# A change to a kernel

A Trainium2 kernel in raw Bass. Each change is traced through the code before it is run; then its result is given, and at the end why.

## The inputs

From the reference program:

~~~python
D_MODEL = 2048
BATCH = 1
SEQ = 256
DEPTH = 1
CHUNK = 64
D_MIX = D_MODEL
D_A = D_MIX // 2
D_B = D_MIX // 4
D_C = D_MIX - D_A - D_B
CONV_A = 3
GMLP_BLOCK = 128
HEADS_B = 4
HEAD_DIM_B = D_B // HEADS_B
CONV_C = 31
D_IN = 3 * D_A + 2 * D_B + 2 * D_C
N_EXPERTS = 32
N_GROUPS = 8
EXPERTS_PER_GROUP = N_EXPERTS // N_GROUPS
TOP_K = 2
D_EXPERT = D_MODEL // 4
MOE_BLOCK = 256
LN_EPS = 1e-5
DEEPNORM_ALPHA = (2 * DEPTH) ** 0.25
DEEPNORM_BETA = (8 * DEPTH) ** -0.25
kernel_name = "hybrid_conv_gmlp_conformer_grouped_moe_deepnorm"
_drawn_inputs = setup_inputs
def setup_inputs(seed: int = 0) -> dict:
    key = jax.random.key(seed)
    ks = jax.random.split(key, 24)
    L, D, E, F = DEPTH, D_MODEL, N_EXPERTS, D_EXPERT
    nrm = lambda k, shape, scale: jax.random.normal(k, shape, jnp.float32) * scale
    return {
        "x": nrm(ks[0], (BATCH, SEQ, D), 1.0),
        "ln_in_g": 1.0 + nrm(ks[1], (D,), 0.02),
        "ln_in_b": nrm(ks[2], (D,), 0.02),
        "w_in": nrm(ks[3], (L, D, D_IN), D ** -0.5),
        "conv_a": nrm(ks[4], (L, CONV_A, D_A), CONV_A ** -0.5),
        "gate_ws": nrm(ks[5], (L, HEADS_B, GMLP_BLOCK, GMLP_BLOCK), GMLP_BLOCK ** -0.5),
        "gate_bs": 1.0 + nrm(ks[6], (L, HEADS_B, GMLP_BLOCK), 0.1),
        "ln_v_g": 1.0 + nrm(ks[7], (L, D_B), 0.02),
        "ln_v_b": nrm(ks[8], (L, D_B), 0.02),
        "conv_c": nrm(ks[9], (L, CONV_C, D_C), CONV_C ** -0.5),
        "conv_c_b": nrm(ks[10], (L, D_C), 0.02),
        "ln_c_g": 1.0 + nrm(ks[11], (L, D_C), 0.02),
        "ln_c_b": nrm(ks[12], (L, D_C), 0.02),
        "w_out": nrm(ks[13], (L, D_MIX, D), DEEPNORM_BETA * D_MIX ** -0.5),
        "ln1_g": 1.0 + nrm(ks[14], (L, D), 0.02),
        "ln1_b": nrm(ks[15], (L, D), 0.02),
        "w_router": nrm(ks[16], (D, E), D ** -0.5),
        "b_router": nrm(ks[17], (E,), 0.01),
        "w1": nrm(ks[18], (L, E, D, F), D ** -0.5),
        "w3": nrm(ks[19], (L, E, D, F), D ** -0.5),
        "w2": nrm(ks[20], (L, E, F, D), DEEPNORM_BETA * F ** -0.5),
        "ln2_g": 1.0 + nrm(ks[21], (L, D), 0.02),
        "ln2_b": nrm(ks[22], (L, D), 0.02),
    }
def setup_inputs(seed=0):
    import zlib
    import numpy as np
    out = dict(_drawn_inputs(seed))
    spreads = {}
    factors = {'ln_v_g': 8.0,
     'ln_v_b': 14.447,
     'conv_c_b': 3.38,
     'ln_c_g': 13.762,
     'ln_c_b': 8.0,
     'ln2_g': 7.641,
     'ln2_b': 7.818}
    for name, (base, spread) in spreads.items():
        noise = np.random.default_rng([zlib.crc32(name.encode()), seed]).standard_normal(out[name].shape)
        drawn = base * np.exp(spread * noise) if base else spread * noise
        out[name] = __import__('jax').numpy.asarray(drawn.astype(out[name].dtype))
    for name, factor in factors.items():
        out[name] = (out[name] * factor).astype(out[name].dtype)
    return out
~~~

## The kernel

This version passes the check below. Parts that the changes do not touch are left out, as marked.

~~~python
from contextlib import ExitStack
import concourse.bass as bass
from concourse import mybir
P = 128
F32 = mybir.dt.float32
F32R = mybir.dt.float32r
I32 = mybir.dt.int32
ALU = mybir.AluOpType
ACT = mybir.ActivationFunctionType
AX_X = mybir.AxisListType.X
EPS = 1e-5
ALPHA = 2.0 ** 0.25
FAR = 1e30
def hybrid_layer(nc, x, ln_in_g, ln_in_b, w_in, conv_a, gate_ws, gate_bs, ln_v_g, ln_v_b,
                 conv_c, conv_c_b, ln_c_g, ln_c_b, w_out, ln1_g, ln1_b, w_router, b_router,
                 w1, w3, w2, ln2_g, ln2_b, out):
    _, SEQ, D = x.shape
    TT = SEQ // P
    KT = D // P
    TAPS_A, D_A = conv_a.shape[1:]
    TAPS_C, D_C = conv_c.shape[1:]
# ... lines 22 to 27 left out
    CW = 512
    CT = CW // P
    NG, GE = 8, 4
    CAP = 64
    BLOCKS = SEQ // CAP
    PAIRS = E // 2
    NC = D // CW
    N_IN = w_in.shape[2] // CW
# ... lines 36 to 52 left out
    UNITS = KT // UNIT
    U_LEN = UNIT * CW
    UNIT_FLOATS = 2 * U_LEN
    assert UNIT_FLOATS == HALF * CW == TT * D
# ... lines 57 to 59 left out
    GROUPS = KT // 4
# ... lines 61 to 68 left out
    with ExitStack() as ctx:
        def sb(name, shape, dt=F32):
            return ctx.enter_context(nc.sbuf_tensor(name, shape, dt))
        def sem(name):
            return ctx.enter_context(nc.semaphore(name))
# ... lines 74 to 79 left out
        area_a = sb("area_a", [P, TT, D])
        area_b = sb("area_b", [P, TT, D])
        c_at = aligned()
        area_c = sb("area_c", [P, KT, SEQ])
        d_at = aligned()
        area_d = sb("area_d", [P, KT, SEQ])
        area_g = sb("area_g", [P, 2, D])
# ... lines 87 to 93 left out
        APART = (c_at - low_at) // (4 * SEQ)
        assert APART * 4 * SEQ == c_at - low_at
        in_both = nc.alloc_sbuf_tensor_at("in_both", [P, APART + KT, SEQ], F32R, offset=low_at)
        in_part = [in_both[:, APART:APART + KT, :], in_both[:, 0:KT, :]]
        assert raw_bytes + 4 * (U_LEN * SPLITS + KT * SEQ) <= 4 * 5 * UNIT_FLOATS
# ... lines 99 to 101 left out
        flat_a = area_a[:].rearrange("p t d -> p (t d)")
        flat_g = area_g[:].rearrange("p t d -> p (t d)")
        def quarter(flat, n):
            return flat[:, n * CT * SEQ:(n + 1) * CT * SEQ]
# ... lines 106 to 113 left out
        at = 0
        smalls = []
        for parts, width in ((CT, PAD_C + SEQ), (CT, PAD_A + SEQ), (1, CW), (CT, ROWS), (HEADS, BLK), (HEADS, BLK),
# ... lines 117 to 129 left out
        before = sb("before", [P, P])
# ... lines 131 to 137 left out
        rstd = sb("rstd", [P, TT, 4])
        v_stats = sb("v_stats", [P, TT, 6])
        c_rstd = sb("c_rstd", [P, 2, SEQ])
# ... lines 141 to 146 left out
        flat_d = area_d[:].rearrange("p k s -> p (k s)")
# ... lines 148 to 164 left out
            "p (t c) -> p t c", t=TT) for i in range(2))
        LAST_COLS = slice((NC - 1) * CW, NC * CW)
        scaled_row = c_rstd[:].rearrange("p r s -> p (r s)")
        gathered = area_c[:].rearrange("p k s -> p (k s)")[:, 0:KT * P].rearrange("p (k s) -> p k s", k=KT)
        hidden_t_2 = area_c[:].rearrange("p k s -> p (k s)")[:, KT * P:KT * P + CW].rearrange("p (f s) -> p f s", f=FT)
# ... lines 170 to 176 stand in the diff
        s_ln, ln_turned, ln_chan_ready = sem("ln_rows_loaded_small"), sem("ln_rows_turned"), sem("ln_chan_ready")
        h_cm_ready = [sem(f"h_channel_major_ready{i}") for i in range(2)]
        in_low_pool = sem("in_low_pool_ready")
        loaded = [sem(f"expert_half_loaded{i}") for i in range(PLACES)]
        second_rows = [sem(f"late_second_quarters_loaded{i}") for i in range(3)]
# ... lines 182 to 187 left out
        normed_pool = sem("last_input_half_normed")
        in_high, in_low = sem("in_high_ready"), sem("in_low_ready")
        consts = sem("consts_ready")
# ... lines 191 to 196 left out
        scale_ready, normed, stats_done = sem("norm_scale_ready"), sem("normed"), sem("stats_done")
# ... lines 198 to 220 left out
        last_normed, last_turned, last_scaled, last_back, last_out = (
            sem(f"last_columns_{name}") for name in ("normed", "turned", "scaled", "turned_back", "out"))
# ... lines 223 to 240 left out
        ln2_scale, ln2_shift = ln2_slot[:, 0:D], ln2_slot[:, D:2 * D]
        def quarter_of(m, r):
            if m == HELD[1]:
                return flat_a[:, r * D:(r + 1) * D]
            if m == HELD[0]:
                return (flat_d[:, 0:D], area_c[:].rearrange("p k s -> p (k s)")[:, KT * P:KT * P + D])[r]
            return slots[slot_of(m)][:, r * D:(r + 1) * D]
# ... lines 248 to 252 left out
        def wide_psum(n):
            banks = psum[:, WIDE[n]:WIDE[n] + CT, :]
            return banks[:, :, 0:SEQ], banks[:, :, SEQ:2 * SEQ]
        def channel_psum(n):
            return chunk_psum(n).rearrange("p b (c s) -> p (b c) s", s=SEQ)
        def spread(row):
            return row.partition_broadcast(P)
        def group_of(g, t):
            half, r = divmod(g, 2)
            rows_of = area_a[:, t, half * D // 2:(half + 1) * D // 2].rearrange("p (s k) -> p k s", s=P)
            return (area_b[:, t, g * CW:(g + 1) * CW].rearrange("p (k s) -> p k s", k=UNIT),
                    rows_of[:, r * UNIT:(r + 1) * UNIT])
        block = ctx.enter_context(nc.Block())
# ... lines 266 to 272 stand in the diff
                part, i = divmod(j, 2)
                return (w1, w3, w2)[part // 2][0, 2 * pair + i].rearrange("(h p r) d -> h p (r d)", h=2, p=P)[part % 2]
            def load_small():
                sp.dma_start(rows[0:TAPS_C, :], conv_c[0]).then_inc(s_small, 16)
                for r, src in enumerate((conv_c_b, ln_c_g, ln_c_b)):
# ... lines 278 to 292 left out
            def load_quarter(m, r):
                sp.dma_start(quarter_of(m, r), half_matrix(m % STEP_UNITS, m // STEP_UNITS)[:, r * D:(r + 1) * D]).then_inc(
# ... lines 295 to 330 left out
                    sp.wait_ge(y_ready, NC * it + NC)
            for freed, quarters in ((UNITS - 3, ((3, 0), (HELD[0], 0))), (UNITS - 2, ((3, 1), (6, 0), (6, 1))),
                                    (UNITS - 1, ((4, 0), (5, 0))), (UNITS, ((4, 1), (5, 1), (7, 0), (HELD[0], 1)))):
                sp.wait_ge(units_done, N_UNITS - UNITS + freed)
                for m, r in quarters:
# ... lines 336 to 342 stand in the diff
            N_HALVES = PAIRS * STEP_UNITS
            in_turn = [m for m in range(SPLIT_FILLS + PLACES) if m not in HELD]
            for i in range(PLACES, in_turn.index(SPLIT_FILLS), 2):
                held = in_turn[i - PLACES]
# ... lines 347 to 364 left out
            def load_pair(m, j, pair):
                for r in range(2):
                    for i in range(2):
                        sp.dma_start(quarter_of(m + i, r), half_matrix(j + i, pair)[:, r * D:(r + 1) * D]).then_inc(
# ... lines 369 to 387 left out
            def load_ln2_rows():
                for r, src in enumerate((ln2_g[0], ln2_b[0])):
                    sp.dma_start(ln2_slot[:, r * D:(r + 1) * D], spread(src)).then_inc(s_g2, 16)
# ... lines 391 to 407 left out
            for h in range(2):
                for t in range(TT):
# ... lines 410 to 412 left out
                    cols = slice(h * D // 2, (h + 1) * D // 2)
                    sp.dma_start(out[0, t * P:(t + 1) * P, cols], area_b[:, t, cols]).then_inc(s_out, 16)
            sp.wait_ge(s_out, 16 * 2 * TT)
        @block.gpsimd
        def _(pool):
            nc.gpsimd.memset(ones[:], 1.0).then_inc(consts, 1)
            nc.gpsimd.memset(mean_w[:], 1.0 / D_C).then_inc(consts, 1)
            pool.wait_ge(consts, 1)
            nc.gpsimd.affine_select(out=ident[:], in_=ones[:], compare_op=ALU.is_equal, fill=0.0, base=0,
                                    pattern=[[-1, P]], channel_multiplier=1).then_inc(consts, 1)
            nc.gpsimd.affine_select(out=before[:], in_=ones[:], compare_op=ALU.is_gt, fill=0.0, base=0,
                                    pattern=[[1, P]], channel_multiplier=-1).then_inc(consts, 1)
            nc.gpsimd.iota(slot_no[:], pattern=[[0, 2 * TT], [1, CAP]], base=1, channel_multiplier=0,
                           allow_small_or_imprecise_dtypes=True).then_inc(consts, 1)
            nc.gpsimd.iota(group_key[:], pattern=[[0, TT], [-1, NG]], base=NG, channel_multiplier=0,
                           allow_small_or_imprecise_dtypes=True).then_inc(consts, 1)
            nc.gpsimd.memset(glu[:, :, 0:PAD_C], 0.0).then_inc(consts, 1)
# ... lines 430 to 459 stand in the diff
                                          area_b[:, t, k * P:(k + 1) * P], ident[:])
                    mm.then_inc(extra_ready, 1)
            pe.wait_ge(s_ln, 16 * 2)
            pe.transpose(psum[:, 7, 0:2 * KT], ln_rows, ident[0:2 * KT, 0:2 * KT]).then_inc(ln_turned, 1)
            def keep_clock(n, bank):
# ... lines 465 to 476 stand in the diff
                return w_high[u % SPLITS], w_low[u % UNITS]
            def wide_channels(n, after):
                for q in range(UNITS):
                    high, low = unit(UNITS * n + q)
                    for k in range(UNIT):
                        kk = UNIT * q + k
                        for c in range(CT):
                            chan_cols = slice(c * P, (c + 1) * P)
# ... lines 485 to 488 left out
                            mm = pe.matmul(bank[:, 0:SEQ], low[:, k, chan_cols], in_part[0][:, kk, :], start=False,
# ... lines 490 to 493 left out
            def channels(n, after=()):
# ... lines 495 to 508 left out
                for q in range(UNITS):
                    if n == 0 and q == 0:
                        w = w_high[0], w_low[0]
                        pe.wait_ge(first_high, 1)
                        pe.wait_ge(first_low, 1)
                    else:
# ... lines 515 to 521 stand in the diff
                        if n == 0 and kk == UNIT // 2:
                            unit(0)
                        for c in range(CT):
                            for a, b in PRODUCTS:
                                mm = pe.matmul(o[:, c, :], w[a][:, k, c * P:(c + 1) * P], in_part[b][:, kk, :],
# ... lines 527 to 531 left out
            def tokens(n, after=()):
# ... lines 533 to 536 left out
                for q in range(UNITS):
                    w = unit(UNITS * n + q)
                    if n == N_IN:
                        pe.wait_ge(in_high, TT * KT // 4 + (1 if q == 0 else UNITS))
                        pe.wait_ge(in_low, GROUPS + (1 if q == 0 else UNITS))
# ... lines 542 to 545 left out
                    for k, t in order:
                        kk = UNIT * q + k
                        for a, b in PRODUCTS:
                            mm = pe.matmul(o[:, t, :], in_part[a][:, kk, t * P:(t + 1) * P], w[b][:, k, :],
# ... lines 550 to 568 left out
            tokens(2)
# ... lines 570 to 572 left out
            z = psum[:, 4:6, :].rearrange("p b (h s) -> p (b h) s", s=SEQ)
# ... lines 574 to 581 left out
            def mean_c():
                pe.wait_ge(drained[0], 3)
                pe.wait_ge(c_summed, 1)
                pe.matmul(psum[:, 6, 0:SEQ], mean_w[:], tile_sums[:, 0, 0:SEQ], start=True, stop=True).then_inc(c_mean, 1)
            def variance_c():
                pe.wait_ge(c_sq, 1)
                pe.matmul(psum[:, 7, 0:SEQ], mean_w[:], tile_sums[:, 2, 0:SEQ], start=True, stop=True).then_inc(c_var, 1)
# ... lines 589 to 593 left out
            def turn_sums(c):
# ... lines 595 to 600 left out
                for t in range(TT):
# ... lines 602 to 607 left out
                    for j in range(CT):
                        at = c * CW + j * P
                        mm = pe.transpose(psum[:, 6 + t, j * P:(j + 1) * P], area_a[:, t, at:at + P], ident[:])
                    mm.then_inc(r_turned, 1)
            def logits_part(c):
# ... lines 613 to 615 left out
                for j in range(CT):
                    mm = pe.matmul(psum[j * E:(j + 1) * E, 4, 0:SEQ], w_scaled[:, CT * c + j, :],
                                   area_d[:, CT * c + j, :], start=c == 0, stop=c == NC - 2, skip_group_check=True)
# ... lines 619 to 627 left out
            def logits_rest():
                for t in range(TT):
                    pe.wait_ge(r_kept, TT * (NC - 1) + t + 1)
                    for k in range(KT - CT, KT):
                        mm = pe.matmul(psum[:, 5, t * E:(t + 1) * E], area_d[:, k, t * P:(t + 1) * P],
# ... lines 633 to 643 left out
            tokens(N_IN)
            tokens(N_IN + 1, {1: [(turn_sums, 0)]})
            tokens(N_IN + 2, {1: [(turn_sums, 1)], 2: [(logits_part, 0)]})
            tokens(N_IN + 3, {0: [(logits_part, 1)], 1: [(turn_sums, 2)], 2: [(logits_part, 2)]})
# ... lines 648 to 650 left out
            keep_clock(7, 4)
# ... lines 652 to 657 left out
            def gather(it, b, g):
                for j in range(4):
                    for t in range(TT):
                        mm = pe.matmul(psum[:, 2 + g % 2, j * P:(j + 1) * P],
                                       area_b[:, t, (4 * g + j) * P:(4 * g + j + 1) * P],
# ... lines 663 to 675 left out
            def arrived_again(i2, n):
# ... lines 677 to 681 left out
                return [[slots[one % SLOTS][:, r * D:(r + 1) * D] for r in range(2)] for one in pair]
# ... lines 683 to 693 left out
            def combine_apart(it, c):
# ... lines 695 to 699 left out
                if last:
                    for t in range(TT):
                        pe.matmul(psum[:, 2 + t, :], ident[:], area_a[:, t, LAST_COLS], start=True, stop=False)
# ... lines 703 to 759 left out
            def hidden_rows(f, halves):
                w = [half[f % 2].rearrange("p (c d) -> p c d", c=NC) for half in halves]
# ... lines 762 to 789 left out
            def last_rows(f, c, halves, signal):
                pe.wait_ge(signal[f], 16 * 2)
                for i in range(2):
                    mm = pe.matmul(psum[i * CAP:(i + 1) * CAP, 4 + c, :], hidden_t_2[:, f, i * CAP:(i + 1) * CAP],
                                   halves[i], start=f == 0, stop=f == FT - 1)
# ... lines 795 to 798 left out
            def last_two_steps():
# ... lines 800 to 843 left out
                for f in range(FT):
                    if f == FT - 1:
                        combine_apart(b, 2)
                    last_rows(f, 3, [narrow[1][:, i, f, :] for i in range(2)], s_tail)
# ... lines 848 to 854 stand in the diff
            last_two_steps()
            pe.wait_ge(flag_ready, 1)
            more = pe.value_load(overflow[0:1, 0:1], min_val=0, max_val=1)
            with pe.If(more > 0):
# ... lines 859 to 878 left out
                pe.wait_ge(last_scaled, t + 1)
                turn_columns(last_nt[:, t, :], 6 + t, last_back)
        @block.scalar
        def _(act):
# ... lines 883 to 894 stand in the diff
                    act.activation(dst, src, ACT.Identity,
                                   scale=rstd[:, t, 2:3], bias=rstd[:, t, 3:4]).then_inc(normed, 1)
            def bring_table(n, function):
                act.activation(table_scratch[:, n:n + 1], ones[:, 0:1], function)
# ... lines 899 to 903 left out
            def input_plain(g):
                t, k = divmod(4 * g, KT)
                act.wait_ge(extra_ready, g + 1)
                for j in range(4):
                    ins = act.activation(area_d[:, k + j, t * P:(t + 1) * P], psum[:, TURN_BANK[g], j * P:(j + 1) * P],
                                         ACT.Identity, scale=ln_chan[:, 0, k + j:k + j + 1],
                                         bias=ln_chan[:, 1, k + j:k + j + 1])
                ins.then_inc(h_cm_ready[1], 1)
            def input_high(g):
                t, k = divmod(4 * g, KT)
                e, n = brought[g]
                act.wait_ge(h_cm_ready[e], n + 1)
# ... lines 916 to 938 stand in the diff
                act.wait_ge(h0_ready, 2 * TT)
                act.dma_start(v_rows[:, 0, :], spread(ln_v_g[0])).then_inc(s_vrow, 16)
                act.dma_start(v_rows[:, 1, :], spread(ln_v_b[0])).then_inc(s_vrow, 16)
                act.dma_start(gate_shift, spread(gate_bs[0])).then_inc(s_vrow, 16)
# ... lines 943 to 953 left out
            def after_chunk(n):
# ... lines 955 to 959 left out
                elif n in WIDE:
                    if n == 7:
                        act.wait_ge(drained[2], 2)
                    dst = {3: u_cm, 5: gated_x[:, :, PAD_A:], 6: area_d[:, 0:CT, :], 7: plain}[n]
# ... lines 964 to 967 left out
            def silu_c():
                act.wait_ge(c_norm, 1)
                for c in range(CT):
                    act.activation(area_d[:, 12 + c, :], yc[:, c, :], ACT.Silu,
                                   scale=chan[:, c, TAPS_C + 1:TAPS_C + 2],
                                   bias=chan[:, c, TAPS_C + 2:TAPS_C + 3]).then_inc(yc_done, 1)
            def output_high(q):
# ... lines 975 to 983 left out
                rows_q = slice(4 * q, 4 * q + 4)
                act.activation(in_part[0][:, rows_q, :], area_d[:, rows_q, :], ACT.Copy).then_inc(in_high, 1)
            def keep_sums(c):
                for t in range(TT):
                    act.wait_ge(r_turned, TT * c + t + 1)
                    act.activation(area_d[:, CT * c:CT * (c + 1), t * P:(t + 1) * P],
                                   psum[:, 6 + t, :].rearrange("p (j s) -> p j s", j=CT),
                                   ACT.Copy).then_inc(r_kept, 1)
            for u in range(1, N_UNITS):
# ... lines 993 to 998 left out
                if u == 4 * UNITS:
                    root(3, slice(0, TT))
# ... lines 1001 to 1023 left out
            act.activation(logit_part, psum[:, 4, 0:SEQ], ACT.Copy).then_inc(part_kept, 1)
            keep_sums(3)
            root(4, slice(0, TT))
# ... lines 1027 to 1029 left out
            act.wait_ge(scale_ready, TT * 2)
            for g in range(UNITS // 2):
                normalise_group(g)
            def keep_gathered(it, groups):
                for g in groups:
                    act.wait_ge(gather_ready, 4 * it + g + 1)
                    for k in range(4 * g, 4 * g + 4):
                        ins = act.activation(gathered[:, k, :], psum[:, 2 + g % 2, k % 4 * P:(k % 4 + 1) * P],
                                             ACT.Identity, scale=gain[:, 0, k:k + 1], bias=gain[:, 1, k:k + 1])
# ... lines 1039 to 1069 left out
            def last_step():
# ... lines 1071 to 1075 left out
                def halves(ap):
                    return ap.rearrange("p (f s) -> p f s", s=P)
                for c in range(NC):
                    keep_y_high(it - 1, c)
                    if c == 1:
                        act.wait_ge(gt_ready, PAIRS)
                        act.activation(last_gain, psum[:, 0, TT * P:TT * P + 2 * CT], ACT.Copy)
                        act.activation(one_hot_t_2[:], halves(psum[:, 0, 0:TT * P]), ACT.Copy).then_inc(gt_drained, 1)
                act.wait_ge(half_turned, 1)
                act.activation(hidden_t_2[:, 0:FT // 2], halves(psum[:, 0, 0:FT // 2 * P]), ACT.Copy).then_inc(half_kept, 1)
                act.wait_ge(ht_ready, PAIRS)
                act.activation(hidden_t_2[:, FT // 2:FT], halves(psum[:, 1, 0:FT // 2 * P]),
# ... lines 1088 to 1106 left out
            root(5, slice(0, TT))
            act.wait_ge(scale_ready, TT * 3)
            for t in range(TT):
                act.activation(last_n[:, t, :], psum[:, 2 + t, :], ACT.Identity,
                               scale=rstd[:, t, 2:3], bias=rstd[:, t, 3:4]).then_inc(last_normed, 1)
            for t in range(TT):
                act.wait_ge(last_turned, t + 1)
                for j in range(CT):
                    ins = act.activation(last_nt[:, t, j * P:(j + 1) * P], psum[:, 4 + t, j * P:(j + 1) * P], ACT.Identity,
                                         scale=last_gain[:, j:j + 1], bias=last_gain[:, CT + j:CT + j + 1])
                ins.then_inc(last_scaled, 1)
            for t in range(TT):
                act.wait_ge(last_back, t + 1)
                act.activation(area_b[:, t, LAST_COLS], psum[:, 6 + t, :], ACT.Copy).then_inc(last_out, 1)
        @block.vector
        def _(dve):
# ... lines 1123 to 1128 left out
            def variance(t):
                v.tensor_scalar(rstd[:, t, 0], mv[:, t, 1], EPS, None, ALU.add).then_inc(var_ready, 1)
            def inverse_root(n, t):
                dve.wait_ge(root_ready, n)
                link(v.reciprocal(rstd[:, t, 2], rstd[:, t, 1]))
            def norm_scale(n, one):
                inverse_root(n, one)
                v.scalar_tensor_tensor(out=rstd[:, one, 3], in0=mv[:, one, 0], scalar=-1.0, in1=rstd[:, one, 2],
                                       op0=ALU.mult, op1=ALU.mult).then_inc(scale_ready, one.stop - one.start)
            def scale_shift(t, h):
# ... lines 1139 to 1153 stand in the diff
                link(v.bn_aggr(mv[:, t, :], stats[:, t]))
                variance(slice(t, t + 1))
# ... lines 1156 to 1165 stand in the diff
                for j in range(4):
                    ins = v.tensor_scalar(area_d[:, k + j, t * P:(t + 1) * P],
                                          psum[:, TURN_BANK[g], j * P:(j + 1) * P], ln_chan[:, 0, k + j:k + j + 1],
                                          ln_chan[:, 1, k + j:k + j + 1], ALU.mult, ALU.add)
                ins.then_inc(h_cm_ready[0], 1)
            def low(u):
                dve.wait_ge(high_ready, u + 1)
# ... lines 1173 to 1183 stand in the diff
                            ALU.subtract).then_inc(low_ready, 1)
            input_plain(1)
            low(1)
            input_low(1)
            input_plain(2)
            low(2)
            input_low(2)
            input_plain(3)
            input_low(3)
            def glu_product():
                dve.wait_ge(drained[0], 1)
                dve.wait_ge(drained[1], 1)
                dve.wait_ge(consts, CONSTS)
                dve.wait_ge(extra_drained, 3)
                dve.wait_ge(h0_ready, 2 * TT)
                link(v.tensor_tensor(glu[:, :, PAD_C:], plain, sigm, ALU.mult))
            def conv_c_taps(first, end):
                for k in range(first, end):
                    for c in range(CT):
# ... lines 1203 to 1205 left out
                        src = glu[:, c, k:k + SEQ]
                        if k == 0:
                            ins = v.tensor_scalar(yc[:, c, :], src, tap, chan[:, c, TAPS_C:TAPS_C + 1],
                                                  ALU.mult, ALU.add)
                        else:
                            ins = v.scalar_tensor_tensor(out=yc[:, c, :], in0=src, scalar=tap, in1=yc[:, c, :],
                                                         op0=ALU.mult, op1=ALU.add)
                        ins.then_inc(conv_c_step, 1)
            v_ps = chunk_psum(2)
            def v_statistics():
# ... lines 1216 to 1219 left out
                variance(slice(0, TT))
            def v_normalise():
                inverse_root(3, slice(0, TT))
                link(v.tensor_scalar(v_tm[:, 0, :], v_ps[:, 0, :], mv[:, 0, 0:1], rstd[:, 0, 2:3],
                                     ALU.subtract, ALU.mult))
                v.tensor_scalar(v_tm[:, 1, :], v_ps[:, 1, :], mv[:, 1, 0:1], rstd[:, 1, 2:3],
                                ALU.subtract, ALU.mult).then_inc(drained[2], 1)
                dve.wait_ge(drained[2], 1)
                dve.wait_ge(s_vrow, 16 * 3)
                link(v.tensor_tensor(v_tm, v_tm, v_rows[:, 0:1, :].to_broadcast([P, TT, CW]), ALU.mult))
                v.tensor_tensor(v_tm, v_tm, v_rows[:, 1:2, :].to_broadcast([P, TT, CW]),
                                ALU.add).then_inc(vn_ready, 1)
            def add_parts(n, dst):
                dve.wait_ge(wide_kept, list(WIDE).index(n) + 1)
                return v.tensor_tensor(dst, dst, wide_psum(n)[1], ALU.add)
            def gate_b():
                dve.wait_ge(z_ready, 1)
                z = psum[:, 4:6, :].rearrange("p b (h s) -> p (b h) s", s=SEQ)
                link(v.tensor_tensor(work[:, :, 0:P], z[:, :, 0:P], gate_shift, ALU.add))
                v.tensor_tensor(work[:, :, P:SEQ], z[:, :, P:SEQ], gate_shift, ALU.add).then_inc(z_used, 1)
                dve.wait_ge(z_used, 1)
                dve.wait_ge(drained[0], 2)
                v.tensor_tensor(area_d[:, 8:12, :], work, u_cm, ALU.mult).then_inc(y_b_done, 1)
            def add_tiles(src, first, summed):
                pair = tile_sums[:, first:first + 2, 0:SEQ]
                link(v.tensor_tensor(pair, src[:, 0:2, :], src[:, 2:4, :], ALU.add))
                v.tensor_tensor(pair[:, 0, :], pair[:, 0, :], pair[:, 1, :], ALU.add).then_inc(summed, 1)
# ... lines 1247 to 1249 left out
            def norm_c_difference():
                dve.wait_ge(c_mean, 1)
                mean = psum[:, 6:7, 0:SEQ].to_broadcast([P, CT, SEQ])
                link(v.tensor_tensor(yc, yc, mean, ALU.subtract))
                link(v.tensor_tensor(sigm, yc, yc, ALU.mult))
                add_tiles(sigm, 2, c_sq)
            def norm_c():
                dve.wait_ge(c_var, 1)
                v.tensor_scalar(c_rstd[:, 0, :], psum[:, 7, 0:SEQ], EPS, None, ALU.add).then_inc(c_varused, 1)
                dve.wait_ge(root_ready, 4)
                link(v.reciprocal(c_rstd[:, 0, :], c_rstd[:, 1, :]))
                v.tensor_tensor(yc, yc, c_rstd[:, 0:1, :].to_broadcast([P, CT, SEQ]), ALU.mult).then_inc(c_norm, 1)
            def router_weights():
                dve.wait_ge(s_rt, 16)
                dve.wait_ge(extra_drained, 2)
                for dst, r in ((w_scaled, 2), (w_rt, 3)):
                    by = ln_chan[:, r, :].unsqueeze(2).to_broadcast([P, KT, E])
                    link(v.tensor_tensor(dst, w_rt, by, ALU.mult))
                link(v.tensor_reduce(w_sums[:, 0, :], w_scaled.rearrange("p k e -> p e k"), AX_X, ALU.add))
                v.tensor_reduce(w_sums[:, 1, :], w_rt.rearrange("p k e -> p e k"), AX_X,
                                ALU.add).then_inc(w_sums_ready, 1)
            def gated_input(a):
# ... lines 1272 to 1276 left out
                v.tensor_tensor(gated_x[:, :, PAD_A:], plain, gated_x[:, :, PAD_A:] if a == 0 else channel_psum(n + 1),
                                ALU.mult).then_inc(drained[2], 1)
                dve.wait_ge(drained[2], 2 + a)
                dve.wait_ge(y_b_done, 1)
            def conv_a_taps(a, begin, end):
                first = CT * TAPS_A * a
                for k in range(begin, end):
                    for c in range(CT):
# ... lines 1285 to 1287 left out
                        src = gated_x[:, c, k:k + SEQ]
                        if k == 0:
                            ins = v.tensor_scalar(work[:, c, :], src, tap, None, ALU.mult)
                        else:
                            ins = v.scalar_tensor_tensor(out=work[:, c, :], in0=src, scalar=tap, in1=work[:, c, :],
                                                         op0=ALU.mult, op1=ALU.add)
                        ins.then_inc(conv_step, 1)
            def gate_a(a):
# ... lines 1296 to 1298 left out
                dst = area_d[:, CT * a:CT * (a + 1), :]
                if a == 0:
                    link(add_parts(n, dst))
                v.tensor_tensor(dst, work, dst if a == 0 else channel_psum(n), ALU.mult).then_inc(drained[0], 1)
            def low_output(q, turn):
                dve.wait_ge(in_high, TT * KT // 4 + turn + 1)
                tiles = slice(4 * q, 4 * q + 4)
                v.tensor_tensor(in_part[1][:, tiles, :], area_d[:, tiles, :], in_part[0][:, tiles, :].bitcast(F32),
                                ALU.subtract).then_inc(in_low, 1)
            def residual(n):
                cols = slice((n - N_IN) * CW, (n - N_IN + 1) * CW)
                for t in range(TT):
# ... lines 1311 to 1314 left out
                    v.scalar_tensor_tensor(out=area_a[:, t, cols], in0=area_b[:, t, cols], scalar=ALPHA,
                                           in1=chunk_psum(n)[:, t, :], op0=ALU.mult, op1=ALU.add).then_inc(
# ... lines 1317 to 1321 left out
                    link(v.bn_stats(stats[:, t, n - N_IN, :], area_a[:, t, cols]))
                    if n == N_MIX - 1:
                        link(v.bn_aggr(mv[:, t, :], stats[:, t]))
            link(v.tensor_reduce(fold[:], ident[:].rearrange("p (j e) -> p e j", e=E), AX_X, ALU.add))
# ... lines 1326 to 1402 left out
            variance(slice(0, TT))
            norm_scale(5, slice(0, TT))
            dve.wait_ge(scale_ready, TT * 2)
# ... lines 1406 to 1411 left out
            for t in range(TT):
                link(v.scalar_tensor_tensor(out=logit_bias[:, t * E:(t + 1) * E], in0=logit_rows[:, 0, :],
                                            scalar=rstd[:, t, 3:4], in1=logit_rows[:, 1, :],
                                            op0=ALU.mult, op1=ALU.add))
            dve.wait_ge(logits_ready, 1)
            for t in range(TT):
                ins = v.scalar_tensor_tensor(out=small[:, t * E:(t + 1) * E], in0=psum[:, 5, t * E:(t + 1) * E],
                                             scalar=rstd[:, t, 2:3], in1=logit_bias[:, t * E:(t + 1) * E],
                                             op0=ALU.mult, op1=ALU.add)
# ... lines 1421 to 1425 left out
            link(v.tensor_tensor(t2(sel), t2(probs), b_rt[:].unsqueeze(1).to_broadcast([P, TT, E]), ALU.add))
# ... lines 1427 to 1437 left out
            link(v.tensor_reduce(g4(wins), beats, AX_X, ALU.add))
            link(v.scalar_tensor_tensor(out=small, in0=wins, scalar=GE - 2.5, in1=sel, op0=ALU.is_ge, op1=ALU.mult))
            scores, first, scratch = (rt_2[:, 2 * TT * E + n * NGT:2 * TT * E + (n + 1) * NGT] for n in range(3))
            link(v.tensor_reduce(scores, g4(small), AX_X, ALU.add))
            best = rstd[:, :, 0]
# ... lines 1443 to 1446 left out
            link(v.tensor_tensor(c3, c3, group_key[:], ALU.mult))
            link(v.tensor_reduce(best, c3, AX_X, ALU.max))
            link(v.tensor_tensor(d3, c3, by_tile, ALU.is_equal))
            v.scalar_tensor_tensor(out=g4(picks), in0=g4(wins), scalar=GE - 2.5,
                                   in1=first.unsqueeze(2).to_broadcast([P, NGT, GE]),
                                   op0=ALU.is_ge, op1=ALU.mult).then_inc(picks_ready, 1)
# ... lines 1453 to 1459 left out
            link(v.scalar_tensor_tensor(out=rank[:, :, 0:E], in0=t2(psum[:, 1, 0:TT * E]), scalar=1.0, in1=t2(picks),
                                        op0=ALU.add, op1=ALU.mult))
            place(0, 0)
            for g in range(UNITS // 2, UNITS):
                for t in range(TT):
                    dst, src = group_of(g, t)
                    v.tensor_scalar(dst, src, rstd[:, t, 2:3], rstd[:, t, 3:4], ALU.mult, ALU.add).then_inc(
# ... lines 1467 to 1469 left out
            link(v.tensor_tensor(small, probs, picks, ALU.mult))
            v.tensor_scalar(overflow[:], best[:, 0:1], float(CAP), None, ALU.is_gt).then_inc(flag_ready, 1)
            dve.wait_ge(flag_ready, 1)
            link(v.tensor_reduce(best, t2(small), AX_X, ALU.add))
            link(v.reciprocal(best, best))
            for b in range(BLOCKS + 1):
                ins = v.tensor_tensor(gate[:, :, b * E:(b + 1) * E], t2(small),
                                      best.unsqueeze(2).to_broadcast([P, TT, E]), ALU.mult)
            ins.then_inc(gates_done, 1)
            for b in range(1, BLOCKS + 1):
                link(v.tensor_scalar(rank[:, :, b * E:(b + 1) * E], rank[:, :, 0:E], -1.0 * CAP * b, None, ALU.add))
# ... lines 1481 to 1484 left out
            def hide(it, last=False):
# ... lines 1486 to 1491 left out
                for h in range(2):
                    cols = slice(h * CW // 2, (h + 1) * CW // 2)
                    ins = v.scalar_tensor_tensor(out=hidden[:, cols].rearrange("p (r n) -> p n r", r=2),
                                                 in0=silu_h[:, cols].rearrange("p (n r) -> p n r", r=2),
                                                 scalar=slot_gate[:],
                                                 in1=psum[:, 1, cols].rearrange("p (n r) -> p n r", r=2),
                                                 op0=ALU.mult, op1=ALU.mult)
# ... lines 1499 to 1501 left out
            def keep_y_low(it, c):
                dve.wait_ge(y_high_ready, NC * it + c + 1)
                v.tensor_tensor(y_low[:, c % 2, :], psum[:, 4 + c, :], y_high[:, c % 2, :].bitcast(F32),
                                ALU.subtract).then_inc(y_drained, 1)
            def keep_combined(c, at):
                dve.wait_ge(comb_ready, c + 1)
                cols = slice(c * CW, (c + 1) * CW)
                v.tensor_scalar(area_a[:, 0, cols], psum[:, at, :], 1.0, None, ALU.mult)
                v.tensor_scalar(area_a[:, 1, cols], psum[:, at + 1, :], 1.0, None, ALU.mult).then_inc(comb_added, 1)
            def add_combined(it, c, at, done=False, fresh=False):
# ... lines 1512 to 1514 left out
                cols = slice(c * CW, (c + 1) * CW)
                v.tensor_tensor(area_a[:, 0, cols], area_a[:, 0, cols], psum[:, at, :], ALU.add)
                v.tensor_tensor(area_a[:, 1, cols], area_a[:, 1, cols], psum[:, at + 1, :],
                                ALU.add).then_inc(comb_added, 1)
                if done:
                    dve.wait_ge(comb_added, NC * it + c + 1)
                    v.bn_stats(stats[:, 0, c, :], area_a[:, 0, cols])
                    v.bn_stats(stats[:, 1, c, :], area_a[:, 1, cols]).then_inc(stats_done, 1)
            def add_last(c):
                dve.wait_ge(comb_ready, NC * (PAIRS - 1) + c + 1)
                cols = slice(c * CW, (c + 1) * CW)
                for t in range(TT):
                    v.tensor_tensor(area_a[:, t, cols], area_a[:, t, cols], psum[:, 2 * (c % 2) + t, :],
                                    ALU.add).then_inc(comb_added if t == TT - 1 else first_added, 1)
            def last_statistics(c, t):
                cols = slice(c * CW, (c + 1) * CW)
                if t == 0:
                    dve.wait_ge(first_added, c + 1)
                    v.bn_stats(stats[:, 0, c, :], area_a[:, 0, cols])
                else:
                    dve.wait_ge(comb_added, NC * (PAIRS - 1) + c + 1)
                    v.bn_stats(stats[:, 1, c, :], area_a[:, 1, cols]).then_inc(stats_done, 1)
# ... lines 1537 to 1548 left out
            def lows_and_adds(it, done, fresh=False):
                for c in range(0, NC, 2):
                    for i in range(2):
                        keep_y_low(it, c + i)
                    for i in range(2):
# ... lines 1554 to 1560 stand in the diff
                    return ap.rearrange("p (s q) -> p s q", q=2 * UNIT)
                for t in range(TT):
                    rows_of = area_b[:, t, half * D // 2:(half + 1) * D // 2].rearrange("p (q s) -> p s q", q=2 * UNIT)
                    link(v.tensor_tensor(by_channel(scaled_row), rows_of[:, part * CAP:(part + 1) * CAP],
                                         by_channel(psum[:, SPREAD_BANK, :]), ALU.mult))
                    cols = area_a[:, t, c * CW:(c + 1) * CW]
                    link(v.tensor_tensor(cols, cols, scaled_row, ALU.add))
                    ins = v.tensor_tensor(cols, cols, psum[:, SPREAD_BANK + 1, :], ALU.add)
# ... lines 1569 to 1595 left out
            with dve.If(more > 0):
                last_two_columns()
                for t in range(TT):
                    ins = v.tensor_scalar(area_a[:, t, LAST_COLS], psum[:, 2 + t, :], 1.0, None, ALU.mult)
# ... lines 1600 to 1609 left out
                for t in range(TT):
                    ins = v.tensor_scalar(psum[:, 2 + t, :], area_a[:, t, LAST_COLS], 1.0, None, ALU.mult)
# ... lines 1612 to 1617 left out
            variance(slice(0, TT))
            dve.wait_ge(s_g2, 16 * 2)
            for m in range(2 * TT):
                h, t = divmod(m, TT)
                cols = slice(0, D // 2) if h == 0 else slice(D // 2, D - CW)
                link(v.scalar_tensor_tensor(out=area_b[:, t, cols], in0=area_a[:, t, cols], scalar=mv[:, t, 0:1],
                                            in1=ln2_scale[:, cols], op0=ALU.subtract, op1=ALU.mult))
                if m == 0:
                    norm_scale(6, slice(0, TT))
                    dve.wait_ge(scale_ready, TT * 3)
                v.scalar_tensor_tensor(out=area_b[:, t, cols], in0=area_b[:, t, cols], scalar=rstd[:, t, 2:3],
                                       in1=ln2_shift[:, cols], op0=ALU.mult, op1=ALU.add).then_inc(y_out, 1)
# ... lines 1630 to 1648 left out
~~~

## The check

Each version is built for the chip and then run in the instruction-level simulator with its race detector on. The run must end, and the outputs must be finite and agree with the reference within bounds. A version can fail by a data race, a semaphore race, a deadlock, NaN or inf, wrong values, a read of memory that it has not written, or a refusal by the build. The simulator fills memory that was never written with NaN and refuses most reads of bytes that still belong to an earlier tile.

## Change 1, to the kernel above

~~~diff
--- before.py
+++ after.py
@@ -170,7 +170,7 @@
         one_hot_t_2 = nc.alloc_sbuf_tensor_at("one_hot_t_2", [P, TT, P], F32R, offset=c_at + 4 * (KT * P + CW))
         s_brt = sem("router_shift_loaded")
         s_rt, s_g2, s_gain = sem("router_weights_loaded"), sem("ln2_rows_loaded"), sem("gain_loaded")
-        s_x = [sem(f"x_loaded{t}") for t in range(TT)]
+        s_x = [[sem(f"x_half_loaded{t}{h}") for h in range(2)] for t in range(TT)]
         s_small, s_ws, s_g, s_vrow, s_out = (
             sem(n) for n in ("rows_loaded", "ws_loaded", "ln_rows_loaded", "v_rows_loaded", "stored"))
         raw_loaded = [sem(f"raw_unit_loaded{i}") for i in range(UNITS)]
@@ -266,7 +266,9 @@
         @block.sync
         def _(sp):
             for t in range(TT):
-                sp.dma_start(area_a[:, t, :], x[0, t * P:(t + 1) * P, :]).then_inc(s_x[t], 16)
+                for h in range(2):
+                    cols = slice(h * D // 2, (h + 1) * D // 2)
+                    sp.dma_start(area_a[:, t, cols], x[0, t * P:(t + 1) * P, cols]).then_inc(s_x[t][h], 16)
             for r, src in enumerate((ln_in_g, ln_in_b)):
                 sp.dma_start(ln_rows[r * KT:(r + 1) * KT, :], src.rearrange("(k p) -> k p", p=P)).then_inc(s_ln, 16)
             def half_matrix(j, pair):
@@ -336,7 +338,7 @@
                     if (m, r) == (HELD[0], 0):
                         sp.wait_ge(half_summed, 1)
                     load_quarter(m, r)
-            sp.wait_ge(normed, 2 * TT - 1 + UNITS // 2 * TT)
+            sp.wait_ge(normed, TT + UNITS // 2 * TT)
             sp.wait_ge(normed_late, 2 * TT)
             for r in range(2):
                 load_quarter(HELD[1], r)
@@ -430,30 +432,26 @@
             nc.gpsimd.memset(gated_x[:, :, 0:PAD_A], 0.0).then_inc(consts, 1)
             pool.wait_ge(consts, 8)
             nc.gpsimd.memset(ws_t[P // 2:P, :, 0:BLK // 2], 0.0).then_inc(consts, 1)
-            pool.wait_ge(scale_ready, TT)
-            nc.gpsimd.tensor_scalar(area_b[:, 1, D // 2:D], area_a[:, 1, D // 2:D], rstd[:, 1, 2:3], rstd[:, 1, 3:4],
-                                    ALU.mult, ALU.add).then_inc(normed_pool, 1)
+            for t, cols in ((0, slice(D // 2, D)), (1, slice(0, D // 2))):
+                pool.wait_ge(scale_ready, t + 1)
+                nc.gpsimd.tensor_scalar(area_b[:, t, cols], area_a[:, t, cols], rstd[:, t, 2:3], rstd[:, t, 3:4],
+                                        ALU.mult, ALU.add).then_inc(normed_pool, 1)
             def input_low(k):
                 pool.wait_ge(in_high, TT * k + 1)
                 tiles = slice(4 * k, 4 * k + 4)
                 nc.gpsimd.tensor_tensor(in_part[1][:, tiles, 0:P], area_d[:, tiles, 0:P],
                                         in_part[0][:, tiles, 0:P].bitcast(F32), ALU.subtract).then_inc(in_low_pool, 1)
             input_low(0)
-            for k in range(1, GROUPS):
-                input_low(k)
             pool.wait_ge(s_rows, 16 * 2)
             nc.gpsimd.tensor_scalar(rows_1, rows_1, ALPHA, None, ALU.mult).then_inc(rows_scaled, 1)
         CONSTS = 9
         @block.tensor
         def _(pe):
             pe.wait_ge(consts, CONSTS)
-            def turn_rows(ready, t):
+            def turn_rows(t):
                 for g in range(KT // 4):
                     if g % 2 == 0:
-                        if 2 * t + g // 2 == 2 * TT - 1:
-                            pe.wait_ge(normed_pool, 1)
-                        else:
-                            pe.wait_ge(ready, 2 * t + g // 2 + 1)
+                        pe.wait_ge(normed if t == g // 2 else normed_pool, t + 1)
                     for j in range(4):
                         k = 4 * g + j
                         mm = pe.transpose(psum[:, TURN_BANK[GROUPS * t + g], j * P:(j + 1) * P],
@@ -465,12 +463,12 @@
                 for _ in range(n):
                     pe.matmul(psum[:, bank, 0:2 * TT * CAP], ones[:], slot_no[:].rearrange("p t s -> p (t s)"),
                               start=True, stop=True)
-            keep_clock(5, 4)
-            turn_rows(normed, 0)
+            keep_clock(1, 4)
+            turn_rows(0)
             pe.wait_ge(ln_chan_ready, 1)
-            turn_rows(normed, 1)
+            turn_rows(1)
             pe.wait_ge(h_cm_ready[0], 1)
-            keep_clock(4, 0)
+            keep_clock(3, 0)
             def unit(u):
                 pe.wait_ge(high_ready, u + 1)
                 pe.wait_ge(low_ready, u + 1)
@@ -515,7 +513,7 @@
                         w = unit(UNITS * n + q)
                     if n == 0:
                         pe.wait_ge(in_high, TT * (q + 1))
-                        pe.wait_ge(in_low_pool, q + 1)
+                        pe.wait_ge(in_low_pool, 1)
                         pe.wait_ge(in_low, q + 1)
                     for k in range(UNIT):
                         kk = UNIT * q + k
@@ -848,7 +846,7 @@
                 combine_apart(b, 3)
             pe.wait_ge(onehot_ready, 1)
             for g in range(2):
-                pe.wait_ge(normed, 2 * TT - 1 + TT * (g + 1))
+                pe.wait_ge(normed, TT + TT * (g + 1))
                 gather(0, 0, g)
             for it in range(PAIRS - 2):
                 step(it, it == 0)
@@ -883,12 +881,11 @@
             def root(n, t):
                 act.wait_ge(var_ready, n)
                 act.activation(rstd[:, t, 1], rstd[:, t, 0], ACT.Sqrt).then_inc(root_ready, 1)
-            def normalise_tile(t, halves):
+            def normalise_half(t):
                 act.wait_ge(scale_ready, t + 1)
-                for h in range(halves):
-                    cols = slice(h * D // 2, (h + 1) * D // 2)
-                    act.activation(area_b[:, t, cols], area_a[:, t, cols], ACT.Identity,
-                                   scale=rstd[:, t, 2:3], bias=rstd[:, t, 3:4]).then_inc(normed, 1)
+                cols = slice(t * D // 2, (t + 1) * D // 2)
+                act.activation(area_b[:, t, cols], area_a[:, t, cols], ACT.Identity,
+                               scale=rstd[:, t, 2:3], bias=rstd[:, t, 3:4]).then_inc(normed, 1)
             def normalise_group(g):
                 for t in range(TT):
                     dst, src = group_of(g, t)
@@ -916,23 +913,23 @@
                 at = slice(k, k + 4), slice(t * P, (t + 1) * P)
                 act.activation(in_part[0][:, at[0], at[1]], area_d[:, at[0], at[1]], ACT.Copy).then_inc(in_high, 1)
             root(1, slice(0, 1))
-            normalise_tile(0, 2)
+            normalise_half(0)
             act.wait_ge(ln_turned, 1)
             act.activation(ln_chan[:, 0:2], psum[:, 7, 0:2 * KT].rearrange("p (r k) -> p r k", r=2),
                            ACT.Copy).then_inc(ln_chan_ready, 1)
             act.wait_ge(ln_chan_ready, 1)
             root(2, slice(1, 2))
-            normalise_tile(1, 1)
             act.wait_ge(raw_loaded[0], 16)
             first, rest = slice(0, UNIT // 2), slice(UNIT // 2, UNIT)
             act.activation(w_high[0][:, first], raw_unit(0)[:, first], ACT.Copy).then_inc(first_high, 1)
+            normalise_half(1)
             input_high(0)
+            input_high(4)
             act.activation(w_high[0][:, rest], raw_unit(0)[:, rest], ACT.Copy).then_inc(high_ready, 1)
-            input_high(4)
             for q in range(1, GROUPS):
-                input_plain(GROUPS + q)
                 if q < SPLITS:
                     high(q)
+                input_plain(GROUPS + q)
                 input_high(q)
                 input_high(GROUPS + q)
             def load_rows():
@@ -1139,15 +1136,13 @@
                 dve.wait_ge(s_g, 32)
                 cols = slice(h * D // 2, (h + 1) * D // 2)
                 dst = area_b[:, t, cols]
-                if 2 * t + h == 2 * TT - 1:
-                    dve.wait_ge(normed_pool, 1)
-                else:
-                    dve.wait_ge(normed, 2 * t + h + 1)
+                dve.wait_ge(normed if t == h else normed_pool, t + 1)
                 link(v.tensor_tensor(dst, dst, area_g[:, 0, cols], ALU.mult))
                 v.tensor_tensor(dst, dst, area_g[:, 1, cols], ALU.add).then_inc(h0_ready, 1)
             for t in range(TT):
-                dve.wait_ge(s_x[t], 16)
                 for c in range(NC):
+                    if c % 2 == 0:
+                        dve.wait_ge(s_x[t][c // 2], 16)
                     link(v.bn_stats(stats[:, t, c, :], area_a[:, t, c * CW:(c + 1) * CW]))
                     if t == 1 and c == 0:
                         norm_scale(1, slice(0, 1))
@@ -1156,10 +1151,10 @@
             norm_scale(2, slice(1, 2))
             dve.wait_ge(ln_chan_ready, 1)
             def input_low(q):
-                tiles = slice(4 * q, 4 * q + 4)
+                tiles, tokens = slice(4 * q, 4 * q + 4), slice(P if q == 0 else 0, SEQ)
                 dve.wait_ge(in_high, TT * (q + 1))
-                v.tensor_tensor(in_part[1][:, tiles, P:SEQ], area_d[:, tiles, P:SEQ],
-                                in_part[0][:, tiles, P:SEQ].bitcast(F32), ALU.subtract).then_inc(in_low, 1)
+                v.tensor_tensor(in_part[1][:, tiles, tokens], area_d[:, tiles, tokens],
+                                in_part[0][:, tiles, tokens].bitcast(F32), ALU.subtract).then_inc(in_low, 1)
             def input_plain(g):
                 t, k = divmod(4 * g, KT)
                 dve.wait_ge(extra_ready, g + 1)
@@ -1173,11 +1168,11 @@
                 v.tensor_tensor(w_low[u % UNITS][:], raw_unit(u), w_high[u % SPLITS][:].bitcast(F32),
                                 ALU.subtract).then_inc(low_ready, 1)
             input_plain(0)
-            input_plain(4)
             first, rest = slice(0, UNIT // 2), slice(UNIT // 2, UNIT)
             dve.wait_ge(first_high, 1)
             v.tensor_tensor(w_low[0][:, first], raw_unit(0)[:, first], w_high[0][:, first].bitcast(F32),
                             ALU.subtract).then_inc(first_low, 1)
+            input_plain(4)
             input_low(0)
             dve.wait_ge(high_ready, 1)
             v.tensor_tensor(w_low[0][:, rest], raw_unit(0)[:, rest], w_high[0][:, rest].bitcast(F32),
@@ -1554,7 +1549,7 @@
                         add_combined(it, c + i, COMBINED[i], done, fresh)
             def scaled_x1(c):
                 dve.wait_ge(rows_spread, c + 1)
-                dve.wait_ge(normed, 2 * TT - 1 + UNITS // 2 * TT)
+                dve.wait_ge(normed, TT + UNITS // 2 * TT)
                 dve.wait_ge(comb_added, NC * (LATE_ROWS + c - 1) + c + 1)
                 half, part = divmod(c, 2)
                 def by_channel(ap):
~~~

### Trace

**Step 1. The hunks** (TT = 2, KT = 16, GROUPS = 4, NC = 4; `U_LEN * 2 == TT * D` gives UNIT = 4, UNITS = 4).
- `s_x` becomes four semaphores `s_x[t][h]`; x is loaded in four DMAs of 1024 columns into `area_a`.
- Sync, PE gather, `scaled_x1`: waits on `normed` start from 2 instead of 3.
- Pool: normalises (tile 0, half 1) and (tile 1, half 0) into `area_b`; keeps only `input_low(0)`.
- PE `turn_rows(t)`: waits on `normed` or `normed_pool` at t+1; `keep_clock` counts drop to 1 (bank 4) and 3 (bank 0).
- PE `channels`: `in_low_pool` wait fixed at 1.
- ACT: `normalise_half(t)` writes half t of tile t; `normalise_half(1)` moves behind the `first_high` copy; `input_high(4)` precedes the `rest` copy; `high(q)` precedes `input_plain`.
- DVE: `scale_shift` waits; per-half `s_x` waits; `input_low(q)` covers tokens 0:256 for q ≥ 1; `input_plain(4)` moves behind `first_low`.

**Step 2. Loads and statistics.** Chunk c covers columns 512c to 512c+512. c = 0 waits `s_x[t][0]` for columns 0:1024, serving c = 0, 1; c = 2 waits `s_x[t][1]`, serving c = 2, 3. Each DMA has its own semaphore, waited at the full 16, as the Trainium skill's "DMA: Bandwidth & Descriptors" asks for transfers in flight together. ACT and Pool read `area_a` without an `s_x` wait. Is their half loaded? Both wait `scale_ready >= t+1`, incremented in `norm_scale`, behind `root_ready`, `var_ready` and `bn_aggr` over all four chunks of tile t. Both DMA waits of tile t lie on that chain.

**Step 3. Who writes each half of `area_b`.**
- (0,0): ACT, `normed` = 1.
- (0,1): Pool, `normed_pool` = 1.
- (1,0): Pool, `normed_pool` = 2.
- (1,1): ACT, `normed` = 2.

All four are written once and are disjoint. `turn_rows(0)`: g = 0 waits `normed >= 1` (tiles k 0 to 7, half 0); g = 2 waits `normed_pool >= 1` (k 8 to 15). `turn_rows(1)`: g = 0 has t ≠ 0, so `normed_pool >= 2`; g = 2 has t == 1, so `normed >= 2`. Each matches its writer. `scale_shift(t, h)` uses `normed if t == h else normed_pool, t + 1`, the same table. Pool's operands are SBUF only, with two fp32 pointer scalars, so they are legal.

**Step 4. Can different increments meet one wait?** The two `normed_pool` increments sit on consecutive Pool instructions. The second is issued behind `pool.wait_ge(scale_ready, 2)`, which does not wait for the first to finish. Each Q7 core takes its share of the first before its share of the second, and an instruction completes when all eight cores are done, so value 1 belongs to (0,1). `normed` value 2 comes from `normalise_half(1)`; `act.wait_ge(ln_chan_ready, 1)` on a later ACT instruction stands between it and `normalise_half(0)`. The values are unambiguous.

**Step 5. Later `normed` counts.** The input stage now adds 2. `normalise_group(g)` for g = 0, 1 adds 2 each: totals 4, 6. Gather waits `TT + TT*(g+1)` = 4, 6. Sync and `scaled_x1` wait `2 + 2*2` = 6. Formerly 5, 7, 7, 7 with a base of 3; all three sites shift by one and are reachable.

**Step 6. `rstd` sharing.** Pool reads `rstd[:, 0, 2:4]` while DVE writes `rstd[:, 1, *]`: other bytes. The next write of columns 2 of both tiles is `inverse_root(3, ...)`. Before it in DVE's stream stand `input_plain(2)` (`extra_ready >= 3`, transposes behind `normed_pool >= 1`) and `input_plain(4)` (`extra_ready >= 5`, behind `normed_pool >= 2`), so Pool's reads have completed. For ACT's read in `normalise_half(1)`, `first_low`'s successor `input_low(0)` waits `in_high >= 2`, later ACT instructions. Closed.

**Step 7. Is there a cycle in the new order?**
- ACT: `root(2)`, `first_high`, then `normalise_half(1)` needs `scale_ready >= 2`, which DVE gives before `ln_chan_ready`.
- DVE `ln_chan_ready` comes from ACT after `ln_turned`, early in ACT's stream, unchanged.
- `input_plain(0)` needs PE group 0; `first_low` needs `first_high`; `input_plain(4)` needs group 4, which needs `normed_pool >= 2` and `ln_chan_ready`, neither dependent on later DVE work.
- ACT `input_high(0)`, `input_high(4)` need those two; `input_low(0)` needs `in_high >= 2`, which they give.
- ACT `rest` copy gives `high_ready` = 1; DVE waits for it after `input_low(0)`.
- q = 1: `high(1)` gives `high_ready` = 2; `input_plain(5)` needs `extra_ready >= 6`; `input_high(1)` needs DVE `input_plain(1)`, which follows the `rest` low. DVE `low(1)` waits `high_ready >= 2`, `input_low(1)` waits `in_high >= 4`. q = 2, 3 repeat with 6 and 8.
- Group 6 needs `normed >= 2`, given before any of these.

The body of `high` and SPLITS are left out. The call keeps its guard `q < SPLITS`, and it moves ahead of one instruction group only. The order of increments on `high_ready`, `in_high` (0, 4, 1, 5, 2, 6, 3, 7) and `h_cm_ready` (DVE 0, 4, 1, 2, 3; ACT 5, 6, 7) is the same, so `brought` still holds. No cycle appears in the printed lines.

**Step 8. The widened `input_low`.** q = 0 writes tokens 128:256 of tiles 0:4; Pool writes tokens 0:128 of them after `in_high >= 1`. q = 1, 2, 3 write all 256 tokens of tiles 4q:4q+4 after `in_high >= 2(q+1)`, which covers `input_high(q)` and `input_high(4+q)`. Its read of `area_d` tokens 0:128 follows DVE's own `input_plain(q)`. Is that same-engine read ordered? The Trainium skill's "VectorE: DVE Perf Modes" warns that it is not safe without a semaphore. The chain is `h_cm_ready[0]` to ACT `input_high(q)` to `in_high`, which closes it. All of `in_part[1]` is written: 16 tiles by 256 tokens.

**Step 9. Waits lost with Pool's removed calls.** They were `in_high >= 3, 5, 7` and three `in_low_pool` increments. PE now waits `in_low_pool >= 1` and `in_low >= q+1`, which covers both token halves for q ≥ 1. `in_low` still totals 4, so `GROUPS + ...` in `tokens` stands. Pool's remaining instruction on `rows_1` waits `s_rows >= 32`; the loading DMAs and the placement of `rows_1` are left out. No other printed line waits on `in_low_pool`.

**Step 10. PSUM.** `keep_clock(1, 4)` still precedes the transposes on PE, and matmuls complete in program order per the Trainium skill's "PSUM — Partial Sum Buffer". `keep_clock(3, 0)` waits `h_cm_ready[0] >= 1`, DVE's read of group 0. Bank 7 is read before `turn_rows(1)` by `ln_chan_ready`. TURN_BANK is left out. The first `channels` matmul waits `in_high >= 2`, so groups 0 and 4 are drained, as before; the deferred `input_plain(4)` is covered by that wait. ACT reads banks of groups 5 to 7, DVE of 0 to 4, with no bank changing reader.

**Step 11. Forecast.** Every new wait has a matching writer and a reachable value, the counts shift consistently, and three more semaphores are small growth. The riskiest new access is DVE's read of `area_d` and `in_part[0]` tokens 0:128 in `input_low(q)`, closed by `dve.wait_ge(in_high, TT * (q + 1))`. Next is PE's transpose of Pool's half (1,0), closed by `normed_pool >= 2`. Residual risk lies in omitted lines that may have leaned on the removed Pool waits. The version is expected to pass.

Verdict before the run: it passes the check (chance of passing: 85 in 100).

### Result

The version failed with a data race.

~~~text
RaceCondition: Serialization hazard (Pool instruction with Q7 core 0 writing SBUF partitions 64-79 then Pool instruction with Q7 core 4 writing SBUF partitions 64-79): the earlier instruction is Pool instruction #14 and engine Pool is only synchronized with Pool instructions through #13 when the current instruction issues; two Q7 cores both reading, or both writing, the same 16 SBUF partitions at the same time can corrupt data and hang the Pool engine (seen on trn2 hardware). Make the Pool engine wait for the earlier instruction's completion before it issues the current one.
Earlier instruction:
I-828 :  PL Memset wait:S[consts_ready]>=8 out=[dt.float32@slot0_set+265504:[[4096, 64], [128, 4], [1, 64]]] mode=Const constant=0  update:S[consts_ready]++1
Current instruction:
I-830 :  PL TensorScalarPtr wait:S[norm_scale_ready]>=1 out=[dt.float32@area_b_set+1024:[[4096, 128], [1, 1024]]] in=[dt.float32@area_a_set+1024:[[4096, 128], [1, 1024]], dt.float32@rstd_set+2:[[8, 128], [1, 1]], dt.float32@rstd_set+3:[[8, 128], [1, 1]]] op0=AluOpType.mult reverse0=False op1=AluOpType.add reverse1=False apply_transpose=False is_tensor_scalar_addr=False is_scalar_tensor_tensor=False is_tensor_tensor_scan=False negate_second_output=False  update:S[last_input_half_normed]++1
~~~

## Trying a fix

The message names Pool's memset of `ws_t[P // 2:P, ...]` (I-828) and its next compute instruction, the new normalisation of `area_b` tile 0 (I-830). Cores count from the operand's start partition: the memset starts at 64, so core 0 writes 64-79; the normalisation starts at 0, so core 4 does. Formerly Pool waited `scale_ready >= 2`, which implied the memset was complete: PE's `consts >= 9`, `ln_turned`, ACT's `ln_chan_ready`, `root(2)`, then `norm_scale(2, ...)`. Change 1's `pool.wait_ge(scale_ready, t + 1)` with t = 0 needs only `root(1)`, before that chain. A repair can make Pool wait for the ninth `consts` increment, the memset's own. Placed once before the loop, that keeps the early start after `scale_ready >= 1`. The other printed Pool pairs after it start at partition 0; the placement of `rows_1` is left out.

~~~diff
--- before.py
+++ after.py
@@ -433,4 +433,5 @@
             pool.wait_ge(consts, 8)
             nc.gpsimd.memset(ws_t[P // 2:P, :, 0:BLK // 2], 0.0).then_inc(consts, 1)
+            pool.wait_ge(consts, 9)
             for t, cols in ((0, slice(D // 2, D)), (1, slice(0, D // 2))):
                 pool.wait_ge(scale_ready, t + 1)
~~~

The printed Pool lines increment `consts` nine times and the memset is the ninth, so `consts >= 9` requires its completion before either normalisation issues. Pool itself supplies all nine, so no cycle arises, and no count changes. The remaining risk is a second fault hidden behind this early stop, likely around `rows_1` or left-out users of `in_part[1]` that leaned on Pool's removed `input_low` calls; the printed chains look closed. Chance of passing: 85 in 100.

The patched version passed the check.

The run bears out that the memset pair was the fault, and the check reported nothing else; the patched version was not run on a chip. The patch cures the fault and keeps all of change 1. It gives up the overlap of the memset's tail with the first normalisation.

## Why change 1 failed

The message gives the rule: where different Q7 cores of two Pool instructions both write, or both read, the same 16 partitions, the later one needs the earlier one's completion first, even in different tensors. The Trainium skill's "GPSIMD Engine Reference" agrees that consecutive Pool instructions are no barrier. Before the change a chain through three other engines protected the pair. On trn2 such a meeting has been seen to corrupt data and hang the engine; whether the cores meet depends on timing.

The trace in hindsight. No step visited the pair of the `ws_t` memset and the first Pool `tensor_scalar`. Step 1 recorded the Pool hunk as "normalises (tile 0, half 1) and (tile 1, half 0)" and missed that the first wait fell from `scale_ready >= TT` to `>= 1`. Step 4 compared only the two new instructions; it never looked at the neighbour above, whose slice `P // 2:P` is printed in the hunk. Asking what value 2 implied and value 1 does not would have shown the memset unordered.

Step 11 placed the residual risk "in omitted lines"; the deciding lines were printed. Its "three more semaphores" is a miscount: `s_x` grows from two to four. In step 6, `input_plain(4)`, not `input_low(0)`, follows `first_low`. The trace named no second fault, and the patched version showed none in its run.

To carry over. When a change lowers, replaces or removes a wait in front of a Pool instruction, check whether the old wait carried, directly or through other engines, the completion of earlier Pool instructions. Look for operands, read or written, that start at another partition, as with a slice `P // 2:P`, since there different cores can serve the same partitions.
